# A change to a kernel

A Trainium2 kernel in Tile. Each change is traced through the code before it is run; then its result is given, and at the end why.

## The inputs

From the reference program:

~~~python
D_MODEL = 1024
BATCH = 1
SEQ = 512
DEPTH = 1
GRID_W = 64
CTX_LEN = 256
NA_HEADS = 8
NA_HEAD_DIM = 64
NA_WIN_ROWS = 8
NA_WIN_COLS = 16
GDN_HEADS = 4
GDN_HEAD_DIM = 128
GDN_CONV = 5
GDN_CHUNK = 64
D_FF = 2816
N_MOD = 9
ROPE_THETA = 10000.0
LN_EPS = 1e-6
NORM_EPS = 1e-6
DEEPNORM_ALPHA = (2 * DEPTH) ** 0.25
DEEPNORM_BETA = (8 * DEPTH) ** -0.25
NA_W = NA_HEADS * NA_HEAD_DIM
GDN_W = GDN_HEADS * GDN_HEAD_DIM
IN_SIZES = (NA_W, NA_W, NA_W, 3 * GDN_W, GDN_W, 2 * GDN_HEADS, 2 * GDN_HEADS, D_MODEL, D_MODEL)
kernel_name = 'hybrid_natten_gdn_macaron_dit_layer'
_drawn_inputs = setup_inputs
def setup_inputs(seed: int = 0) -> dict:
    key = jax.random.key(seed)
    ks = jax.random.split(key, 22)
    f32 = jnp.float32
    def nrm(k, shape, scale=1.0):
        return jax.random.normal(k, shape, f32) * scale
    n_in = sum(IN_SIZES)
    dt = jnp.exp(jax.random.uniform(ks[14], (DEPTH, 2, GDN_HEADS), f32, math.log(1e-3), math.log(1e-1)))
    return {
        'x': nrm(ks[0], (BATCH, SEQ, D_MODEL)),
        'c': nrm(ks[1], (BATCH, D_MODEL)),
        'ctx': nrm(ks[2], (BATCH, CTX_LEN, D_MODEL)),
        'c_ctx': nrm(ks[3], (D_MODEL,)),
        'w_ada': nrm(ks[4], (DEPTH, D_MODEL, N_MOD * D_MODEL), 0.5 * D_MODEL ** -0.5),
        'b_ada': nrm(ks[5], (DEPTH, N_MOD * D_MODEL), 0.02),
        'ln_g': 1.0 + nrm(ks[6], (DEPTH, 3, D_MODEL), 0.02),
        'ln_b': nrm(ks[7], (DEPTH, 3, D_MODEL), 0.02),
        'ffn1_w_in': nrm(ks[8], (DEPTH, D_MODEL, 2 * D_FF), D_MODEL ** -0.5),
        'ffn1_w_out': nrm(ks[9], (DEPTH, D_FF, D_MODEL), DEEPNORM_BETA * D_FF ** -0.5),
        'w_in': nrm(ks[10], (DEPTH, D_MODEL, n_in), D_MODEL ** -0.5),
        'na_rpb': nrm(ks[11], (DEPTH, NA_HEADS, 2 * NA_WIN_ROWS - 1, 2 * NA_WIN_COLS - 1), 0.1),
        'gdn_conv_w': nrm(ks[12], (DEPTH, GDN_CONV, 3 * GDN_W), GDN_CONV ** -0.5),
        'gdn_a_log': jnp.log(jax.random.uniform(ks[13], (DEPTH, 2, GDN_HEADS), f32, 1.0, 16.0)),
        'gdn_dt_bias': dt + jnp.log(-jnp.expm1(-dt)),
        'gdn_norm_w': 1.0 + nrm(ks[15], (DEPTH, GDN_HEAD_DIM), 0.02),
        'w_pa': nrm(ks[16], (DEPTH, NA_W, D_MODEL), NA_W ** -0.5),
        'w_pb': nrm(ks[17], (DEPTH, GDN_W, D_MODEL), GDN_W ** -0.5),
        'w_o': nrm(ks[18], (DEPTH, D_MODEL, D_MODEL), DEEPNORM_BETA * D_MODEL ** -0.5),
        'ffn2_w_in': nrm(ks[19], (DEPTH, D_MODEL, 2 * D_FF), D_MODEL ** -0.5),
        'ffn2_w_out': nrm(ks[20], (DEPTH, D_FF, D_MODEL), DEEPNORM_BETA * D_FF ** -0.5),
    }
def setup_inputs(seed=0):
    import zlib
    import numpy as np
    out = dict(_drawn_inputs(seed))
    spreads = {}
    factors = {'ctx': 5.743,
     'c_ctx': 3.452,
     'b_ada': 7.221,
     'na_rpb': 8.0,
     'gdn_a_log': 5.941,
     'gdn_dt_bias': 3.325,
     'gdn_norm_w': 8.0}
    for name, (base, spread) in spreads.items():
        noise = np.random.default_rng([zlib.crc32(name.encode()), seed]).standard_normal(out[name].shape)
        drawn = base * np.exp(spread * noise) if base else spread * noise
        out[name] = __import__('jax').numpy.asarray(drawn.astype(out[name].dtype))
    for name, factor in factors.items():
        out[name] = (out[name] * factor).astype(out[name].dtype)
    return out
~~~

## The kernel

This version passes the check below. Parts that the changes do not touch are left out, as marked.

~~~python
from contextlib import nullcontext
import math
from contextlib import ExitStack
import numpy as np
import concourse.bass as bass
import concourse.tile as tile
from concourse import mybir
F32 = mybir.dt.float32
F32R = mybir.dt.float32r
AF = mybir.ActivationFunctionType
ALU = mybir.AluOpType
AX = mybir.AxisListType.X
PSUM = bass.MemoryType.PSUM
DRAM = bass.MemoryType.DRAM
P = 128
D = 1024
KT = D // P
NX = 512
NCT = 256
NF = 22
HF = NF // 2
EPS = 1e-6
ALPHA = 2.0 ** 0.25
NEG = -1.0e30
NA_C0 = (0, 8, 24, 32)
FWD_CH = (0, 1, 2, 3, 4, 5)
BWD_CH = (1, 0, 5, 4, 3, 2)
MSTR = P * P + P
C_MF = 0
C_MB = 128
C_U = 256
C_L = 384
C_SL = 512
C_SF = 640
C_N = 768
SEC = {"qa": 0, "ka": 512, "va": 1024, "q": 1536, "k": 2048, "v": 2560, "z": 3072, "ab": 3584, "ga": 3600, "gb": 4624}
def _win_index():
    tiles, idx = [], {}
    for name, n in (("k", 4), ("v", 4), ("q", 4), ("va", 4), ("ka", 4), ("qa", 4), ("z", 4), ("ga", 8), ("gb", 8)):
        for m in range(n):
            idx[(name, m)] = len(tiles)
            tiles.append(SEC[name] + m * P)
    return tiles, idx
WIN_COLS, WIN_IDX = _win_index()
def body(ctx, tc, I, out, dbg=None):
    nc = tc.nc
    V, S, G, T = nc.vector, nc.scalar, nc.gpsimd, nc.tensor
    dbg = dbg or {}
    def pool(name, side="left", space=None):
        kw = dict(name=name, bufs=1, reuse_waits="tile")
        if space is not None:
            kw["space"] = space
        else:
            kw["side"] = side
        g = tc.tile_pool(**kw)
        st = ExitStack()
        p = st.enter_context(g)
        return p, st.close
    uid = [0]
    def tl(p, shape, tag, bufs=1, dt=F32):
        uid[0] += 1
        return p.tile(list(shape), dt, name=f"{tag}_{uid[0]}", tag=tag, bufs=bufs)
    def tt(e, o, a, b, op):
        e.tensor_tensor(o, a, b, op)
# ... lines 65 to 78 left out
    colc = tl(cp, [P, 72], "colc")
    marks = {}
    def rsqrt_eps(sp, src, n, scale=None, eng=G):
        ve = tl(sp, [P, n], f"ve{n}", 4)
        if scale is None:
            marks["ve"] = eng.tensor_scalar(ve[:], src, EPS, None, op0=ALU.add).ins
        else:
            G.tensor_scalar(ve[:], src, scale, EPS, op0=ALU.mult, op1=ALU.add)
        rs = tl(sp, [P, n], f"rs{n}", 4)
        G.tensor_tensor(rs[:], ve[:], mhalf[:, 0:n], ALU.pow)
        return rs
    def ln_stats(sp, src):
        st = tl(sp, [P, 2, 6], "bst", 4)
        V.bn_stats(st[:, 0, :], src[:, 0:512])
        V.bn_stats(st[:, 1, :], src[:, 512:1024])
        mv = tl(sp, [P, 2], "bmv", 4)
        V.bn_aggr(mv[:], st[:])
        return mv, rsqrt_eps(sp, mv[:, 1:2], 1, eng=V)
    def ln_norm(sp, dst, src, act=False, eng=V):
        mv, rs = ln_stats(sp, src)
        if act:
            nb = tl(sp, [P, 1], "nb", 4)
            marks["nb"] = V.tensor_scalar(nb[:], mv[:, 0:1], rs[:, 0:1], -1.0, op0=ALU.mult, op1=ALU.mult).ins
            marks["y"] = S.activation(dst, src[:], AF.Identity, bias=nb[:, 0:1], scale=rs[:, 0:1]).ins
        else:
            eng.tensor_scalar(dst, src[:], mv[:, 0:1], rs[:, 0:1], op0=ALU.subtract, op1=ALU.mult)
    def split(src, hi, lo, behind=()):
        with tc.issue_after(behind[0]) if behind and behind[0] else nullcontext():
            S.copy(hi, src)
        with tc.issue_after(behind[1]) if behind else nullcontext():
            marks["lo"] = V.tensor_tensor(lo, src, hi.bitcast(F32), ALU.subtract).ins
    def to_u(tp, pp, xn, uh, ul, c0, scale, shift, tag="u32", behind=()):
        u32 = tl(tp, [P, KT, P], tag)
        for hb in range(2):
# ... lines 113 to 119 left out
            ks = slice(hb * 4, hb * 4 + 4)
            split(u32[:, ks], uh[:, ks, c0:c0 + P], ul[:, ks, c0:c0 + P], behind)
        return u32
    class Stream:
        def __init__(self, wp, srcs, bufs, ahead):
            self.wp, self.srcs, self.bufs, self.ahead = wp, list(srcs), bufs, ahead
            self.q, self.i, self.extra, self.raw, self.behind = [], 0, {}, None, {}
        def fill(self, n):
            while len(self.q) < n and self.i < len(self.srcs):
                src, p, bufs, rp, rb = self.srcs[self.i], self.wp, self.bufs, self.wp, self.bufs
                if isinstance(src, tuple):
                    if src[1] not in self.extra:
                        return
                    p, bufs, rp, rb = self.extra[src[1]]
                    src = src[0]
                c = src.shape[-1]
                raw = self.raw() if self.raw else tl(rp, [P, D], "wr", rb)
                marks["raw"] = nc.sync.dma_start(raw[:, 0:c], src).ins
                hi = tl(p, [P, D], "wh", bufs, F32R)
                lo = tl(p, [P, D], "wl", bufs, F32R)
                split(raw[:, 0:c], hi[:, 0:c], lo[:, 0:c], self.behind.get(self.i, ()))
                self.q.append((hi, lo))
                self.i += 1
        def get(self, ahead=None):
            self.fill((self.ahead if ahead is None else ahead) + 1)
            return self.q.pop(0)
    def mm3(ps, wh, wl, uh, ul, nk=KT):
        for k in range(nk):
            mm3k(ps, wh, wl, uh, ul, k, nk)
    def mm3k(ps, wh, wl, uh, ul, k, nk=KT):
        a, b = wh[:, k * P:k * P + P], wl[:, k * P:k * P + P]
        T.matmul(ps, a, uh[:, k, :], start=(k == 0), stop=False)
        T.matmul(ps, a, ul[:, k, :], start=False, stop=False)
        marks["mm"] = T.matmul(ps, b, uh[:, k, :], start=False, stop=(k == nk - 1)).ins
    def down(pp, ws, hs, ntt, kl, pre=(), between=None, after=None, pieces=0, post=(), n=None):
        banks = [[tl(pp, [P, 512], "ps", 8) for _ in range(2)] for _ in range(ntt)]
        done = [0] * ntt
        def one(i, t, wh, wl, cols=((0, 0, 512), (1, 0, 512)), first=None, last=None):
            hh, hl = hs[i]
            if first is None:
                first, last = done[t] == 0, done[t] == nk - 1
                done[t] += 1
            sl = slice(t * P, (t + 1) * P)
            for j, (a, b) in enumerate(((hh, wh), (hh, wl), (hl, wh))):
                for d, c0, c1 in cols:
                    T.matmul(banks[t][d][:, c0:c1], a[:, sl], b[:, d * 512 + c0:d * 512 + c1], start=first and j == 0, stop=last and j == 2)
        nk = n or len(hs)
        n = nk - len(pre) - len(post)
# ... lines 168 to 177 left out
        if tail:
            for t in range(ntt):
                if pieces and t == ntt - 1:
                    n = 1024 // pieces
                    for c in range(0, 1024, n):
# ... lines 183 to 190 left out
    def to_row(t, pp, cols, row):
        ps = tl(pp, [8, P], "ps", 8)
        T.transpose(ps[:], cols, ident)
        S.activation(t[:], ps[:], AF.Copy, scale=0.5)
        nc.sync.dma_start(row, t[:])
    def bcast_row(dst, row):
        nc.sync.dma_start(dst[:], row.rearrange("k p -> (k p)")[None].broadcast_to([P, D]))
    def load_ln(p, i):
        g = tl(p, [P, D], "lng")
        b = tl(p, [P, D], "lnb")
        nc.sync.dma_start(g[:], I["ln_g"][i:i + 1, :].broadcast_to([P, D]))
        nc.sync.dma_start(b[:], I["ln_b"][i:i + 1, :].broadcast_to([P, D]))
        return g, b
    def post_ln(sp, t, g, b):
        mv, rs = ln_stats(sp, t)
        V.scalar_tensor_tensor(t[:], t[:], mv[:, 0:1], g[:], op0=ALU.subtract, op1=ALU.mult)
        marks["x2"] = V.scalar_tensor_tensor(t[:], t[:], rs[:, 0:1], b[:], op0=ALU.mult, op1=ALU.add).ins
    def ffn_unit(tp, pp, A, B, uh, ul, n, hh, hl):
        pa = tl(pp, [P, n], "ps", 8)
        pb = tl(pp, [P, n], "ps", 8)
        mm3(pa[:], A[0], A[1], uh, ul)
        mm3(pb[:], B[0], B[1], uh, ul)
        glu(tp, pa, pb, n, hh, hl)
    gated_by = [None]
    def glu(tp, pa, pb, n, hh, hl):
        s = tl(tp, [P, NX], "fs", 2)
        S.activation(s[:, 0:n], pa[:], AF.Silu)
        gated_by[0] = V.tensor_tensor(s[:, 0:n], s[:, 0:n], pb[:], ALU.mult).ins
        split(s[:, 0:n], hh[:, 0:n], hl[:, 0:n])
    def dot_cols(tp, raw, crow, col, c, alone=False):
        pr = raw if alone else tl(tp, [P, D], "adap")
        V.scalar_tensor_tensor(pr[:], raw[:], 1.0, crow, op0=ALU.mult, op1=ALU.mult, accum_out=col[:, c:c + 1])
    def spread_crow(pp, r, w):
        ps = [tl(pp, [P, 512], "ps", PSB[0]) for _ in range(2)]
        for d in range(2):
            T.matmul(ps[d][:], one_row[:], r[0:1, w, d * 512:(d + 1) * 512], start=True, stop=True)
        for d in range(2):
            S.activation(r[:, w, d * 512:(d + 1) * 512], ps[d][:], AF.Silu)
    def ada_gen(tps, raw_of, crow):
        for sec in range(2, 8):
            which = [(0, colx)] + ([(1, colc)] if sec < 5 else [])
            sl = slice(sec * 8, sec * 8 + 8)
            for k in range(KT):
                raw = raw_of[0]()
                nc.sync.dma_start(raw[:], I["w_adaT"][sec * KT + k])
                with tc.issue_after(marks["dot"]):
                    for w, col in which:
                        dot_cols(tps[0], raw, crow[:, w], col, sec * 8 + k, sec > 4)
# ... lines 239 to 245 left out
    def secs(col, s):
        return col[:, s * 8:s * 8 + 8]
    wp, close_wp = pool("w")
    WB = 2
# ... lines 250 to 254 left out
    CX = 384
# ... lines 256 to 269 left out
    def raw1():
        raws[0] += 1
        k = raws[0] % 5
        return tl(tp, [P, D], "wr") if k == 0 else tl(tp, [P, D], "ra", 2) if k > 2 else tl(wp, [P, D], "wr", WB)
    def rows(w, ks):
        return [w[k * P:(k + 1) * P, :] for k in ks]
    def tok_src(kind, t):
        return I["x" if kind == "x" else "ctx"][t * P:(t + 1) * P, :]
    xn = {"x": [], "c": []}
    def modulate_k(pp, kind, k):
# ... lines 280 to 291 left out
        S.activation(u32, ps[:], AF.Identity, bias=col[:, k:k + 1], scale=col[:, 8 + k:9 + k])
        split(u32, uh[:, k, c0:c0 + n], ul[:, k, c0:c0 + n])
    def order1():
        t = lambda fs: [I["up1"][2 * f + j] for f in fs for j in range(2)]
        dn = lambda a, b: rows(I["dn1"], range(a, b))
        o = t(range(F0, N1)) + t(range(N1)) + dn(0, N1) + dn(0, N1 - 2)
        return [(w, "x") if j % 3 == 1 else w for j, w in enumerate(o)]
    def h_x():
        h = tl(hxp, [P, 2, NX], "hx", N1, F32R)
        return h[:, 0], h[:, 1]
    def h_c():
        h = tl(hcp, [P, 2, NCT], "hc", N1, F32R)
        return h[:, 0], h[:, 1]
# ... lines 305 to 307 left out
    PSB = [2]
# ... lines 309 to 321 left out
    def start_f(f):
        for j in range(2):
            raw = raw0[j]
            nc.sync.dma_start(raw, I["up1"][2 * f + j])
            if 2 * f + j < 3:
                hi, lo = [(tl(wp, [P, D], n, WB, F32R) if 2 * f + j < 2 else tl(wx, [P, D], n, 1, F32R))[:] for n in ("wh", "wl")]
            else:
                hi, lo = [tl(hxp, [P, 2, NX], "hx", N1, F32R)[:].rearrange("p a n -> p (a n)") for _ in range(2)]
            split(raw, hi, lo)
            w0.append((hi, lo))
            acc0.append(tl(pp0, [P, NX], "acc", 2 * F0))
    def start_mm(i, k):
        (wh, wl), ps, sl = w0[i], acc0[i][:], slice(k * P, (k + 1) * P)
        T.matmul(ps, wh[:, sl], uxh[:, k, :], start=(k == 0), stop=False)
        T.matmul(ps, wh[:, sl], uxl[:, k, :], start=False, stop=False)
        T.matmul(ps, wl[:, sl], uxh[:, k, :], start=False, stop=(k == KT - 1))
    for k in range(KT):
# ... lines 339 to 341 left out
        for i in range(len(w0)):
            for kk in range(0 if k < F0 and i >= 2 * k else k, k + 1):
                start_mm(i, kk)
    hx, hc = [], []
# ... lines 346 to 363 left out
    def rows_out(p, tag, bufs):
        while rows_due:
            to_row(tl(p, [P, 512], tag, bufs)[0:8, 0:P], pp, *rows_due.pop(0))
    def ada_step(n=1, behind="lo"):
        marks["dot"] = marks[behind]
        for _ in range(n):
            next(ada, None)
# ... lines 371 to 377 left out
    def sums(k):
        a, b, c, d = ur[k][:, 0], ur[k][:, 1], ur[k + 4][:, 0], ur[k + 4][:, 1]
        for o, i0, i1 in ((a, b, a), (b, d, b), (d, d, a), (c, c, d)):
            V.tensor_tensor(o, i0, i1, ALU.subtract)
        split(b, uh[:, k, L1], ul[:, k, L1])
        for i, t in ((5, a), (6, d), (4, c)):
            trow[i, k] = r = row_tile(F32R)
            split(t, r[:, 0], r[:, 1])
    close_st0()
    hcp, close_hcp = pool("hc1", "right")
# ... lines 388 to 395 left out
    def t_sums(j):
        if j < 4:
            with tc.issue_after(marks["lo"]):
                sums(j)
        else:
            ada_step()
        if j == 0:
            load_g(0)
    class Seven:
        def __init__(self, f):
            self.f, self.w = f, {}
            self.ra, self.rb = tl(tp, [P, D], "ra", 2), tl(wp, [P, D], "wr", WB)
            nc.sync.dma_start(self.ra[:], I["up1"][2 * f])
            nc.sync.dma_start(self.rb[:], I["up1"][2 * f + 1])
        def keep(self, src, hi, lo, ns):
            split(src, hi, lo)
            for j, n in enumerate(ns):
                c = slice(512 * j, 512 * j + 512)
                self.w[n] = hi[:, c], lo[:, c]
        def prep_a(self):
            self.keep(self.ra[:], tl(wx, [P, D], "wh", 1, F32R)[:], tl(wx, [P, D], "wl", 1, F32R)[:], (1, 2))
        def prep_s(self):
            s, rb = sraw[0], self.rb
            V.tensor_tensor(s[:, 0:512], rb[:, 0:512], rb[:, 512:], ALU.add)
            V.tensor_tensor(s[:, 512:D], s[:, 0:512], self.ra[:, 0:512], ALU.subtract)
            self.keep(s[:, 0:D], tl(wp, [P, D], "wh", WB, F32R)[:], tl(wp, [P, D], "wl", WB, F32R)[:], (5, 6))
        def prep_3(self):
            s = sraw[0]
            V.tensor_tensor(s[:, D:], self.ra[:, 512:], s[:, 512:D], ALU.subtract)
            self.keep(s[:, D:], tl(tp, [P, 512], "fs", 2, F32R)[:], tl(tp, [P, 512], "fs", 2, F32R)[:], (3,))
        def prep_b(self):
            ra, rb = self.ra, self.rb
            V.tensor_tensor(rb[:, 0:512], ra[:, 0:512], rb[:, 0:512], ALU.subtract)
            self.keep(rb[:], tl(wp, [P, D], "wh", WB, F32R)[:], tl(wp, [P, D], "wl", WB, F32R)[:], (7, 4))
        def product(self, i):
            ps = tl(pp, [P, CX], "ps", 8)
            wh, wl = self.w[i]
            for k, (mh, ml) in enumerate(moved[i]):
                a, b = wh[:, k * P:(k + 1) * P], wl[:, k * P:(k + 1) * P]
                T.matmul(ps[:], a, mh, start=k == 0, stop=False)
                T.matmul(ps[:], a, ml, start=False, stop=False)
                T.matmul(ps[:], b, mh, start=False, stop=k == 3)
            return ps[:]
        def run(self, r):
# ... lines 440 to 459 left out
            V.tensor_tensor(c21, c21, self.product(4), ALU.add)
            marks["h"] = V.tensor_tensor(c1[:], c1[:], c2[:], ALU.mult).ins
            nc.gpsimd.dma_start(hd[self.f - N1].rearrange("p (a n) -> p a n", a=2), c1[:])
            if r:
# ... lines 464 to 466 left out
    def load_g(w):
        g[:] = [tl(tp, [P, 512], "fs", 2) for _ in range(2)]
        row = gates[(w, 2)].rearrange("k p -> (k p)")[None]
        for d in range(2):
            nc.sync.dma_start(g[d][:], row[:, d * 512:(d + 1) * 512].broadcast_to([P, 512]))
# ... lines 472 to 490 left out
    NHX = 9
# ... lines 492 to 498 left out
    def raw2():
        raws2[0] += 1
        return tl(tp, [P, D], "wr") if raws2[0] % 2 else tl(sgp, [P, D], "wr")
# ... lines 502 to 519 left out
    def evac1(p, banks, acc, out, g):
        out_sum, nm = tl(p, [P, 2], "os", 6), tl(p, [P, 1], "nm", 6)
        for d in range(2):
            sl = slice(d * 512, (d + 1) * 512)
            h = tl(p, [P, 512], "h1", 2)
            V.tensor_tensor(h[:], banks[d][:], g[:, sl], ALU.mult)
            V.scalar_tensor_tensor(out[:, sl], h[:], 1.0, acc[:, sl], op0=ALU.mult, op1=ALU.add, accum_out=out_sum[:, d:d + 1])
        V.tensor_scalar(nm[:], out_sum[:, 0:1], out_sum[:, 1:2], -1.0 / D, op0=ALU.add, op1=ALU.mult)
        return nm
    def spread(p, src, nm):
        sq = tl(p, [P, D], "sq")
        ss = tl(p, [P, 1], "ss", 4)
        S.activation(sq[:], src[:], AF.Square, bias=nm[:, 0:1], accum_out=ss[:, 0:1])
        return rsqrt_eps(p, ss[:, 0:1], 1, 1.0 / D)
# ... lines 534 to 550 left out
    def u2(p, pp, kind, t, y):
        uh, ul, col = (uxh, uxl, colx) if kind == "x" else (uch, ucl, colc)
        to_u(p, pp, y, uh, ul, t * P, secs(col, 4), secs(col, 3))
    wp2, close_wp2 = pool("w1b")
    NT = 4
# ... lines 556 to 561 left out
    def h_load(t, src):
        nc.sync.dma_start(t[:, 1].bitcast(F32), src)
        split(t[:, 1].bitcast(F32), t[:, 0], t[:, 1])
        return t[:, 0], t[:, 1]
    def h_split(n):
        while len(hx) < min(n, N2):
            hx.append(h_load(tl(hxp, [P, 2, NX], "hx", NHX, F32R), hd[len(hx), :, 0:NX]))
    def h_split_c(n):
        while len(hc) < min(n, N2):
            hc.append(h_load(tl(hcp, [P, 2, NCT], "hc", N2, F32R), hd[len(hc), :, NX:]))
    def h_next(j):
        h_split(j + 7)
        h_split_c(2 * j + 2)
        if j > 3:
            with tc.issue_after(marks["raw"]):
                nc.sync.dma_start(accx[j - 4][:], accd[j - 4])
        ada_step(ADA3[j])
# ... lines 579 to 603 left out
    def between(j):
        if j in FIN1:
            t = FIN1.index(j)
            u2(fc, pp, "x", t, finish1(fc, "x", t, accx[t], nms[t]))
    def after(t, j, banks):
        if j == NT - 1:
            nms.append(evac1(lp, banks, x1c[t], x1c[t], gc))
# ... lines 611 to 615 left out
    FILLS = [(n, 0) for n in ("qa", "ka", "va")] + [(n, m) for m in range(8) for n in ("ga", "gb")]
# ... lines 617 to 619 left out
    src = [I["wab"] if n == "ab" else I["w" + n][m] if n in ("pa", "pb") else I["win"][WIN_IDX[(n, m)]] for n, m in order]
    ws2 = Stream(wp, [(w, "a") if j < 24 and j % 3 == 2 else w for j, w in enumerate(src)], WB, 2)
    ws2.fill(2)
    close_wp2()
# ... lines 624 to 638 left out
    def win_w(name, m):
        assert next(names) == (name, m)
        return ws.get()
    def win_x(w, halves=1):
        px = tl(pm, [P, NX], *PMB)
        n = NX // halves
        for i in range(halves):
            mm3(px[:, i * n:(i + 1) * n], w[0], w[1], uxh[:, :, i * n:(i + 1) * n], uxl[:, :, i * n:(i + 1) * n])
        return px
    def win_c(w):
        pc = tl(pm, [P, NCT], *PMB)
        mm3(pc[:], w[0], w[1], uch, ucl)
        return pc
    def fill_spill(p, name, m, dst, parts=1):
        w = win_w(name, m)
        px = tl(pm, [P, NX], *PMB)
        for k in range(KT):
            if k and k % (KT // parts) == 0:
                yield
            mm3k(px[:], w[0], w[1], uxh, uxl, k)
# ... lines 659 to 697 left out
    NR = 3
# ... lines 699 to 761 left out
    def conv(px, pc, j):
        C = tl(ga_, [P, 772], "convc", 2)
        R = convr[cvn[0] % NR]
# ... lines 765 to 774 left out
    def to_tok(C, lo, n):
        ps = tl(pg, [P, n, P], "pg", 5)
        for t in range(n):
            T.transpose(ps[:, t, :], C[:, lo + t * P:lo + (t + 1) * P], ident)
        return ps
    def l2n(ps, dst, n):
        sq = tl(ga_, [P, 4, P], "sq", 2)
        S.activation(sq[:, 0:n], ps[:], AF.Square)
        ss = tl(ga_, [P, 4], "ss", 2)
        V.tensor_reduce(ss[:, 0:n], sq[:, 0:n], AX, ALU.add)
        rs = rsqrt_eps(ga_, ss[:, 0:n], n)
        V.tensor_tensor(dst, ps[:], rs[:, :, None].to_broadcast([P, n, P]), ALU.mult)
    def rot(kn, dst):
        t1 = tl(ga_, [P, 4, P], "t1")
        t2 = tl(ga_, [P, 4, P], "t2")
        V.tensor_tensor(t1[:], kn[:], rope[:, 0], ALU.mult)
        kv = kn[:].rearrange("p t (a h f) -> p (t a) h f", a=2, h=2)
        sv = rope[:, 1].rearrange("p t (a h f) -> p (t a) h f", a=2, h=2)
        tv = t2[:].rearrange("p t (a h f) -> p (t a) h f", a=2, h=2)
        V.tensor_tensor(tv[:, :, 0], kv[:, :, 1], sv[:, :, 0], ALU.mult)
        V.tensor_tensor(tv[:, :, 1], kv[:, :, 0], sv[:, :, 1], ALU.mult)
        G.tensor_tensor(dst, t1[:], t2[:], ALU.add)
    def unit_k(h):
        w = win_w("k", h)
        C = conv(win_x(w), win_c(w), 4 + h)
# ... lines 800 to 812 left out
    def unit_v(h):
        w = win_w("v", h)
        C = conv(win_x(w), win_c(w), 8 + h)
        yield
        for c0, lo, n in ((0, 0, 2), (2, 260, 4)):
            ps = to_tok(C, lo, n)
            S.copy(vtok[h][:, c0:c0 + n], ps[:])
    def unit_q(h):
        C = conv(win_x(win_w("q", h)), None, h)
        yield
        ps = to_tok(C, 260, 4)
        kn = tl(ga_, [P, 4, P], "kn", 2)
        l2n(ps, kn[:], 4)
        rot(kn, kn[:])
        yield
        ps = tl(pg, [P, 4, P], "pg", 5)
        for t in range(4):
            T.transpose(ps[:, t, :], kn[:, t, :], ident)
        S.activation(qT[h][:], ps[:], AF.Copy, scale=128.0 ** -0.5)
    def unit_kc(m):
        pc = win_c(win_w("ka", m))
        c = tl(ga_, [P, NCT], "vsc", 2)
        S.copy(c[:], pc[:])
        nc.sync.dma_start(kcd[m], c[:])
        yield
    def unit_vc(m):
        pc = win_c(win_w("va", m))
        c = tl(ga_, [P, NCT], "vsc", 2)
        S.copy(c[:], pc[:])
        yield
        ps = tl(pg, [P, 2, P], "pg", 5)
        for q in range(2):
            T.transpose(ps[:, q, :], c[:, q * P:(q + 1) * P], ident)
        t = tl(ga_, [P, 2, P], "vcs")
        V.tensor_copy(t[:], ps[:])
        nc.sync.dma_start(vcd[m], t[:])
# ... lines 849 to 858 left out
    next(units[0])
    with tc.issue_after(marks["mm"]):
        T.matmul(tl(pp, [P, 512], "ps", 8)[:, 0:64], uxh[:, 0, 0:P], uxh[:, 0, 0:64], start=True, stop=True)
    u2(fc, pp, "c", 1, ys[1])
# ... lines 863 to 884 left out
    RATE = {"g": (2, 3.0, 0.7), "l": (7.2,), "i": (1.5, 0, 0), "s": (0.7, 0.9, 0.5)}
    NBT, NAT, NT6, NTT = 8, 8, 1, 2
    last = [None]
    def mm(*a, **k):
        last[0] = T.matmul(*a, **k).ins
    def mt(*a):
        last[0] = T.transpose(*a).ins
    def fill_steps():
        dst = {"qa": qad, "ka": kad, "va": vad, "ga": gad, "gb": gbd}
        for n, m in FILLS:
            for _ in fill_spill(spool[0], n, m, dst[n], FS):
                done[0] += 1
                yield
    fills, due = fill_steps(), [0.0]
    def turn(kind, i):
        due[0] += RATE[kind][i]
        while due[0] >= 1:
            due[0] -= 1
            with tc.issue_after(last[0]):
                next(fills, None)
    def mats_of(s):
        return [(0, FWD_CH[s], 0), (0, FWD_CH[s], 1), (1, BWD_CH[s], 0), (1, BWD_CH[s], 1)]
# ... lines 907 to 933 left out
    def decay_place(s, p):
        if s == 2 or s < 2 and p == 1:
            a = 2 * (s == 2)
            return oaccs[p if s == 2 else s][:, a:a + 2].rearrange("p a b c -> p (a b) c")
        return tl(gb_, [P, 4, P], "Dt", 2)[:]
    def gram(p, s, bd, g):
# ... lines 940 to 942 left out
        for m, (d, c, i) in enumerate(mats):
            msk = cst[:, (C_MF if d == 0 else C_MB):][:, 0:P]
            with tc.issue_after(marks["At" if s > 3 else "Bt"]) if s > 1 else nullcontext():
                V.scalar_tensor_tensor(Dt[:, m], Dt[:, m], gcum[:, d, s, 2 * p + i:2 * p + i + 1], msk, op0=ALU.subtract, op1=ALU.add)
        S.activation(Dt[:], Dt[:], AF.Exp)
        Bt, At = tl(gq, [P, 4, P], "Bt", NBT), None
        for n, t in enumerate(products(p, s)):
            if n == 0:
                for m, (d, c, i) in enumerate(mats):
                    b = V.scalar_tensor_tensor(Bt[:, m], t[m] if s == 1 else t[:, m], beta[:, d, s, 2 * p + i:2 * p + i + 1], Dt[:, m], op0=ALU.mult, op1=ALU.mult)
                if s < 2:
                    marks["Bt"] = b.ins
                nc.sync.dma_start(bass.AP(bd.tensor, bd.offset + g * MSTR, [[P, P], [4 * MSTR, 4], [1, P]]), Bt[:])
            else:
                At = tl(gq, [P, 4, P], "At", NAT)
                a = V.tensor_tensor(At[:], t[:], Dt[:], ALU.mult)
                if s < 4:
                    marks["At"] = a.ins
        return Bt, At
    def base_inverse(bd, rd):
        L = tl(gb_, [P, 32, 32], "L")
# ... lines 964 to 988 left out
    def inverse(bi, st, rd, Bts):
# ... lines 990 to 1006 left out
        py = tl(pgq, [P, 4, 32], "pi", 2)
# ... lines 1008 to 1012 left out
        Y = tl(gq, [P, 4, 32], "Y2", 2)
# ... lines 1014 to 1032 left out
        py = tl(pgq, [P, 4, 64], "pi", 2)
# ... lines 1034 to 1049 left out
    def bc4(t, s, p):
        return t[:, :, s, 2 * p:2 * p + 2, None].to_broadcast([P, 2, 2, P])
    def v4(t):
        return t.rearrange("p (d i) c -> p d i c", d=2)
# ... lines 1054 to 1077 left out
            kt = tl(gq, [P, 4, P], "ktail")
            for m, (d, c, i) in enumerate(mats):
                S.activation(kt[:, m], ktok[2 * p + i][:, c], AF.Copy, scale=etg[:, d, s, 2 * p + i:2 * p + i + 1])
            ps = tl(pgq, [P, 4, P], "pc", 2)
            for m in range(4):
                mm(ps[:, m, :], kt[:, m], vn[:, m], start=True, stop=True)
            turn("s", s // 2)
            Sn = tl(gq, [P, 4, P], f"S{p}", 2)
            if Sst is None:
                V.tensor_copy(Sn[:], ps[:])
            else:
                for m, (d, c, i) in enumerate(mats):
                    V.scalar_tensor_tensor(Sn[:, m], Sst[:, m], egt[:, d, s, 2 * p + i:2 * p + i + 1], ps[:, m], op0=ALU.mult, op1=ALU.add)
        if s >= 2:
            o1 = tl(pgq, [P, 4, P], "pc", 2)
            for m, (d, c, i) in enumerate(mats):
                mm(o1[:, m, :], qT[2 * p + i][:, c - 2], Sst[:, m], start=True, stop=True)
            turn("s", s // 2)
            ot = tl(gq, [P, 4, P], "otmp")
            V.tensor_tensor(v4(ot[:]), v4(o1[:]), bc4(eg, s, p), ALU.mult)
            o2 = tl(pgq, [P, 4, P], "pc", 2)
            for m in range(4):
                mm(o2[:, m, :], At[:, m], vn[:, m], start=True, stop=True)
            turn("s", s // 2)
            if s < 4:
                V.tensor_tensor(oacc[:, cf - 2], ot[:, 0:2], o2[:, 0:2], ALU.add)
                V.tensor_tensor(oacc[:, cb - 2], ot[:, 2:4], o2[:, 2:4], ALU.add)
            else:
                V.tensor_tensor(ot[:], ot[:], o2[:], ALU.add)
                G.tensor_tensor(oacc[:, cf - 2], oacc[:, cf - 2], ot[:, 0:2], ALU.add)
                G.tensor_tensor(oacc[:, cb - 2], oacc[:, cb - 2], ot[:, 2:4], ALU.add)
        return Sn
    def gdn_out(p):
        oacc = oaccs[p]
        for t2 in range(2):
            o = oacc[:, 2 * t2:2 * t2 + 2].rearrange("p t i c -> p (t i) c")
            sq = tl(gq, [P, 4, P], "r", 2)
            S.activation(sq[:], o, AF.Square)
            ss = tl(gq, [P, 4], "ss", 2)
            V.tensor_reduce(ss[:], sq[:], AX, ALU.add)
            rs = rsqrt_eps(gq, ss[:], 4, 1.0 / 128.0)
            V.tensor_tensor(o, o, rs[:, :, None].to_broadcast([P, 4, P]), ALU.mult)
        for i in range(2):
            ps = tl(pgq, [P, 4, P], "pc", 2)
            for t in range(4):
                mt(ps[:, t, :], oacc[:, t, i, :], ident)
            o = tl(gq, [P, 4, P], "vn", 2)[:].rearrange("p t c -> p (t c)")
            S.activation(o, ps[:].rearrange("p t c -> p (t c)"), AF.Copy, scale=nw[:, 0:1])
            nc.sync.dma_start(obd[2 * p + i], o)
    Sst = [None, None]
    res, rds, inv = {}, {}, {}
    def grams(bi):
        bd = tl(dp, [16 * MSTR], f"bd{bi}")[:]
        rds[bi] = tl(dp, [64, 1024], f"rd{bi}")[:]
        for j in (0, 2, 1, 3) if bi == 0 else range(4):
            res[(bi, j)] = gram(j % 2, 2 * bi + j // 2, bd, 2 * (j % 2) + j // 2)
        return base_inverse(bd, rds[bi])
    def step(gen, n=8):
        for _ in range(n):
            next(gen, None)
    def inv_of(bi, st):
        inv[(bi, 2 * st)], inv[(bi, 2 * st + 1)] = inverse(bi, st, rds[bi], [res[(bi, 2 * st + p)][0] for p in range(2)])
    def scan_of(bi, j):
        p = j % 2
        Sst[p] = scan_step(p, 2 * bi + j // 2, inv[(bi, j)], res[(bi, j)][1], Sst[p])
    for _ in range(N0 * FS):
        next(fills)
    step(grams(0))
    base = grams(1)
    turn("l", 0)
    inv_of(0, 0)
    step(base, 4)
    inv_of(0, 1)
    step(base)
    scan_of(0, 0)
    scan_of(0, 1)
    base = grams(2)
    scan_of(0, 2)
    step(base, 2)
    scan_of(0, 3)
    step(base, 2)
    inv_of(1, 0)
    step(base, 2)
    scan_of(1, 0)
    step(base)
    close_gb()
    ne, close_ne = pool("ne", "right")
    def att_load(p, m, behind=(None, None)):
        qk = []
        for n, c, src in (("qa", NX, qad), ("ka", NX, kad), ("kc", NCT, kcd)):
            hi, lo = tl(p, [P, c], n + "h", 1, F32R), tl(p, [P, c], n, 1, F32R)
            nc.sync.dma_start(lo[:].bitcast(F32), src[m])
            with tc.issue_after(behind[0]) if behind[0] else nullcontext():
                S.copy(hi[:], lo[:].bitcast(F32))
            G.tensor_tensor(lo[:], lo[:].bitcast(F32), hi[:].bitcast(F32), ALU.subtract)
            qk.append((hi[:], lo[:]))
        bias = tl(p, [P, 3, 2, 256], "bias")
        nc.sync.dma_start(bias[:], I["na_bias"][:, :, 2 * m:2 * m + 2, :].rearrange("t p h k -> p t h k"))
        va = tl(p, [P, NX], "va")
        nc.sync.dma_start(va[:], vad[m])
        w = tl(p, [P, 4, 8, 32], "vst")
        pv = va[:].rearrange("p (r c) -> p r c", c=64)
        with tc.issue_after(behind[1]) if behind[1] else nullcontext():
            for b in range(4):
                S.copy(w[:, b], pv[:, :, NA_C0[b]:NA_C0[b] + 32])
        return *qk, bias, w
    ready = att_load(ne, 0)
    scan_of(1, 1)
    inv_of(1, 1)
    inv_of(2, 0)
    scan_of(1, 2)
    scan_of(1, 3)
    inv_of(2, 1)
    for j in range(4):
        scan_of(2, j)
    for p in range(2):
        gdn_out(p)
    if "ob" in dbg:
        nc.sync.dma_start(dbg["ob"].rearrange("p m t -> m p t"), obd)
    while done[0] < (len(FILLS) - NLATE) * FS or done[0] % FS:
        next(fills)
    close_gq()
    close_gd()
    close_pgq()
    close_pm()
    pm, close_pm = pool("pmc", space=PSUM)
    pg, close_pg = pool("pgc", space=PSUM)
    PMB[:] = "pm", 1
    np_, close_npj = pool("nproj")
    oah = tl(np_, [P, 4, NX], "oah", 1, F32R)
    oal = tl(np_, [P, 4, NX], "oal", 1, F32R)
    obh = tl(np_, [P, 4, NX], "obh", 1, F32R)
    obl = tl(np_, [P, 4, NX], "obl", 1, F32R)
    yb = tl(np_, [P, KT, NX], "yb")
    na_, close_na = pool("na")
    def att_values(w):
        wf = w[:].rearrange("p b r c -> p b (r c)")
        vw = tl(na_, [P, 4, 2, P], "vw", 2)
        for hb in range(2):
            ps = tl(pg, [P, 4, P], "pt", 2)
            for q in range(4):
                b, kt = hb * 2 + q // 2, q % 2
                T.transpose(ps[:, q, :], wf[:, b, kt * P:(kt + 1) * P], ident)
            V.tensor_copy(vw[:, hb * 2:hb * 2 + 2].rearrange("p b k c -> p (b k) c"), ps[:])
        return vw
    def attend(m, qa, ka, kc, bias, w, between):
        vc = tl(na_, [P, 2, P], "vc", 2)
        nc.sync.dma_start(vc[:], vcd[m])
        po = tl(pg, [P, 4, P], "po", 1)
        dg = [tl(na_, [P, NX], "z", 2)[:].rearrange("p (b i c) -> p b i c", b=2, i=2) for _ in range(2)]
        for b in range(4):
            pts = []
            sc = tl(pg, [P, 2, 512], "sc", 2)
            for o, k in ((0, [t.rearrange("p (r c) -> p r c", c=64)[:, :, NA_C0[b]:NA_C0[b] + 32] for t in ka]), (256, kc)):
                for j, (u, v) in enumerate(((0, 0), (0, 1), (1, 0))):
                    for i in range(2):
                        r = slice(i * 64, i * 64 + 64)
                        last = T.matmul(sc[:, i, o:o + 256], qa[u][r, b * P:(b + 1) * P], k[v][r], start=j == 0, stop=j == 2, tile_position=(i * 64, 0))
            between(m, b, last.ins)
            V.tensor_tensor(sc[:, :, 0:256], sc[:, :, 0:256], bias[:, (0, 1, 1, 2)[b]], ALU.add)
            nm = tl(na_, [P, 2], "nm", 4)
            V.tensor_reduce(nm[:], sc[:], AX, ALU.max, negate=True)
            pr = tl(na_, [P, 2, 512], "pr", 2)
            sm = tl(na_, [P, 2], "sm", 4)
            for i in range(2):
                S.activation(pr[:, i], sc[:, i], AF.Exp, bias=nm[:, i:i + 1], accum_out=sm[:, i:i + 1])
            marks["rec"] = V.reciprocal(sm[:], sm[:]).ins
            for i in range(2):
                G.tensor_scalar(dg[b // 2][:, b % 2, i], ident, sm[:, i:i + 1], None, op0=ALU.mult)
            for i in range(2):
                pt = tl(pg, [P, 4, P], "pt", 2)
                for q in range(4):
                    T.transpose(pt[:, q, :], pr[:, i, q * P:(q + 1) * P], ident)
                pT = tl(na_, [P, 4, P], "pT", 4)
                marks["pT", b] = S.copy(pT[:], pt[:]).ins
                pts.append(pT)
            if b == 0:
                vw = att_values(w)
            if m == 0:
                ob_part(b)
            for q in range(4):
                for i, pT in enumerate(pts):
                    f = slice(i * 64, i * 64 + 64)
                    vv = vw[:, b, q, f] if q < 2 else vc[:, q - 2, f]
                    T.matmul(po[f, b, :], vv, pT[:, q, :], start=(q == 0), stop=(q == 3), tile_position=(0, i * 64))
        ri = tl(pg, [P, 4, P], "pt", 2)
        for b in range(4):
            for i in range(2):
                T.matmul(ri[i * 64:i * 64 + 64, b, :], ones[:], dg[b // 2][:, b % 2, i], start=True, stop=True, tile_position=(0, i * 64))
        rv = tl(na_, [P, NX], "ob", 2)[:].rearrange("p (b c) -> p b c", b=4)
        S.copy(rv, ri[:])
        oa = tl(na_, [P, NX], "oa", 2)
        rc = lambda t: t.rearrange("p b (r c) -> p r b c", c=16)
        V.tensor_tensor(oa[:].rearrange("p (r b c) -> p r b c", b=4, c=16), rc(po[:]), rc(rv), ALU.mult)
        if "oa" in dbg:
            nc.sync.dma_start(dbg["oa"][:, m], oa[:])
        split(oa[:], oah[:, m], oal[:, m])
    def ob_load(m):
        nc.sync.dma_start(yb[:, m], obd[m])
        nc.sync.dma_start(yb[:, 4 + m], zd[m])
    def ob_split(m, b):
        split(yb[:, m], obh[:, m], obl[:, m], (marks["pT", b], marks["rec"]))
    def ob_part(b):
        if b:
            ob_split(b - 1, b)
        with tc.issue_after(marks["rec"]):
            V.scalar_tensor_tensor(yb[:, b], yb[:, 4 + b], 0.5, yb[:, b], op0=ALU.mult, op1=ALU.mult)
        if b == 3:
            ob_split(3, 3)
    spool[0] = na_
    def gated(name, gd, m, oh, ol):
        wh, wl = win_w(name, m)
        gt = tl(np_, [P, NX], "gt", 2)
        nc.sync.dma_start(gt[:], gd[m])
        ps = tl(pm, [P, NX], *PMB)
        mm3(ps[:], wh, wl, oh, ol, 4)
        return gt, ps
    pbs = iter(range(8))
    SLOTS = ((1, 0), (1, 1), (1, 3), (2, 1), (2, 3), (3, 0), (3, 2), (3, 3))
    def between(m, b, scores):
        if m == 0:
            ob_load(b)
        if m == 3:
            wso.fill(b + 1)
        if (m, b) in SLOTS:
            with tc.issue_after(scores):
                j = next(pbs)
                gt, ps = gated("pb", gbd, j, obh, obl)
                V.scalar_tensor_tensor(yb[:, j], gt[:], 1.0, ps[:], op0=ALU.add, op1=ALU.mult)
    for m in range(4):
        if m == 3:
            close_ne()
            close_ux()
            h2a, close_h2a = pool("h2a", "right")
            wb, close_wb = pool("w3", "right")
            wso = Stream(wp, [(w, k) if k else w for w, k in zip(rows(I["w_o"], range(KT)), ("b", "b", "b", "b", "o", "o", "o", ""))], WB, 1)
            wso.extra = {"b": (wb, 4, np_, 2)}
        attend(m, *ready, between)
        if m == 0:
            for _ in fills:
                pass
        if m < 3:
            ready = att_load((na_, ne)[m % 2], m + 1, (marks["pT", 1], marks["pT", 2]) if m == 0 else (None, None))
    close_na()
    close_pg()
    close_pm()
    pm, close_pm = pool("pmd", space=PSUM)
    PMB[:] = "pm", 4
    NH = 4
    yp, close_yp = pool("yp", "right")
    yh = tl(yp, [P, KT, NX], "yh", 1, F32R)
    yl = tl(yp, [P, KT, NX], "yl", 1, F32R)
    wo, close_wo = pool("wo", "right")
    wso.extra["o"] = (wo, 3, np_, 2)
    for m in range(8):
        wso.fill(min(4 + (m + 1) // 2, 7))
        gt, ps = gated("pa", gad, m, oah, oal)
        V.scalar_tensor_tensor(gt[:], gt[:], 1.0, ps[:], op0=ALU.add, op1=ALU.mult)
        G.tensor_tensor(yb[:, m], yb[:, m], gt[:], ALU.add)
        split(yb[:, m], yh[:, m], yl[:, m])
    close_npj()
    close_pm()
    pp, close_pp = pool("pp3", space=PSUM)
    x2d = tl(dp, [4, P, D], "x2d")
    up, close_up = pool("u3")
    tl(up, [P, 16], "gap")
    uxh = tl(up, [P, KT, NX], "uxh", 1, F32R)
    uxl = tl(up, [P, KT, NX], "uxl", 1, F32R)
    tl(up, [P, 48], "gap2")
    lp, close_lp = pool("l3")
    gx = tl(lp, [P, D], "gx")
    bcast_row(gx, gates[(0, 5)])
    lng, lnb = load_ln(lp, 1)
    def finish2(t, banks):
        x2 = tl(lp, [P, D], "xr", 2)
        nc.gpsimd.dma_start(x2[:], x1d[t])
        for d in range(2):
            sl = slice(d * 512, (d + 1) * 512)
            h = tl(lp, [P, 512], "h1")
            V.tensor_tensor(h[:], banks[d][:], gx[:, sl], ALU.mult)
            V.scalar_tensor_tensor(x2[:, sl], x2[:, sl], ALPHA, h[:], op0=ALU.mult, op1=ALU.add)
        post_ln(lp, x2, lng, lnb)
        if "x2" in dbg:
            nc.sync.dma_start(dbg["x2"][t * P:(t + 1) * P, :], x2[:])
        y = tl(lp, [P, D], "y1", 2)
        ln_norm(lp, y[:], x2, act=True)
        nc.scalar.dma_start(x2d[t], x2[:])
        return y
    u32s = {}
    def u3(t, y):
        u32s[t] = to_u(lp if t < 3 else lp2, pp, y, uxh, uxl, t * P, secs(colx, 7), secs(colx, 6),
                       behind=(None, norms[3]["ve"]) if t == 2 else ())
    def u3_sums():
        lo, hi = slice(0, 4), slice(4, 8)
        us = []
        for t in (2, 3):
            sl = slice((t - 2) * P, (t - 1) * P)
            a, b = tl(lp, [P, D], "y1", 2)[:].rearrange("p (k c) -> p k c", k=KT), u32s[t]
            V.tensor_tensor(a, uxh[:, :, sl].bitcast(F32), uxl[:, :, sl].bitcast(F32), ALU.add)
            for o, i0, i1 in ((a[:, lo], b[:, lo], a[:, lo]), (b[:, lo], b[:, hi], b[:, lo]), (b[:, hi], b[:, hi], a[:, lo]), (a[:, hi], a[:, hi], b[:, hi])):
                V.tensor_tensor(o, i0, i1, ALU.subtract)
            us.append((sl, a, b))
        for sl, a, b in us:
            for src, (h, l) in ((a, t14), (b[:], t32)):
                split(src, h[:, :, sl], l[:, :, sl])
    ys, norms = [], []
    def after(t, j, banks):
        if j == KT - 1:
            ys.append(finish2(t, banks))
            norms.append(dict(marks))
        if t > 1 and j == JU:
            u3(t - 2, ys[t - 2])
    JU, FU = 2, (1, 3)
    down(pp, wso, [(yh[:, k], yl[:, k]) for k in range(KT)], 4, KT, after=after)
    close_wo()
    close_yp()
    up2, close_up2 = pool("t3", "right")
    tl(up2, [P, 16], "gap")
    t14 = [tl(up2, [P, KT, NX // 2], n, 1, F32R) for n in ("t14h", "t14l")]
    t32 = [tl(up2, [P, KT, NX // 2], n, 1, F32R) for n in ("t32h", "t32l")]
    tl(up2, [P, 48], "gap2")
    wc, close_wc = pool("w4", "right")
    lp2, close_lp2 = pool("l3b")
    hs = []
    key = lambda j: "" if j in (0, 5) else "b" if j < 5 else "c"
    src = [I["up2"][i] for i in range(2 * NH)]
    ws = Stream(wp, [(w, key(j)) if key(j) else w for j, w in enumerate(src)], WB, 2)
    ws.extra = {"b": (wb, 4, wp, WB), "c": (wc, 2, wp, WB)}
    ws.behind = {j: (norms[t]["y"], norms[u][m]) for j, t, u, m in ((2, 1, 2, "nb"), (3, 1, 2, "nb"), (4, 2, 3, "x2"), (5, 2, 3, "x2"), (6, 2, 3, "nb"), (7, 2, 3, "nb"))}
    def h2(p, n):
        hs.append((tl(p, [P, NX], "hh", n, F32R), tl(p, [P, NX], "hl", n, F32R)))
        return hs[-1]
    w0 = []
    hh0 = [h2(h2a, NH) for _ in range(NH)]
    for i in range(2):
        sl = slice(256 * i, 256 * i + 256)
        for f, h in enumerate(hh0):
            if i == 0:
                w0.append((ws.get(), ws.get(2 * NH - 2 - 2 * f)))
                if f in FU:
                    u3(2 + FU.index(f), ys[2 + FU.index(f)])
            ffn_unit(lp, pp, *w0[f], uxh[:, :, sl], uxl[:, :, sl], 256, h[0][:, sl], h[1][:, sl])
            if i and f == 0:
                with tc.issue_after(gated_by[0]):
                    u3_sums()
    close_wc()
    close_lp2()
    close_lp()
    tp, close_tp = pool("t2")
    sw, close_sw = pool("sw")
    def blocks(f):
        ra, rb = tl(wp, [P, D], "wr", WB), tl(sw, [P, D], "rb", 2)
        nc.sync.dma_start(rb[:], I["up2"][2 * f + 1])
        nc.sync.dma_start(ra[:], I["up2"][2 * f])
        a11, a12, a21, a22 = ra[:, 0:512], ra[:, 512:1024], rb[:, 0:512], rb[:, 512:1024]
        s, sl, sh = [tl(sw, [P, 3, 512], n, b, d) for n, b, d in (("s", 1, F32), ("sl", 2, F32R), ("sh", 2, F32R))]
        V.tensor_tensor(s[:, 0], a21, a22, ALU.add)
        V.tensor_tensor(s[:, 1], s[:, 0], a11, ALU.subtract)
        G.tensor_tensor(a21, a11, a21, ALU.subtract)
        V.tensor_tensor(s[:, 2], a12, s[:, 1], ALU.subtract)
        ah, al = tl(wp, [P, D], "wh", WB, F32R), tl(wp, [P, D], "wl", WB, F32R)
        bh, bl = tl(sw, [P, D], "bh", 2, F32R), tl(sw, [P, D], "bl", 2, F32R)
        split(ra[:], ah[:], al[:])
        split(s[:, 0], sh[:, 0], sl[:, 0])
        split(s[:, 1:], sh[:, 1:], sl[:, 1:])
        split(rb[:], bh[:], bl[:])
        S_ = lambda j: (sh[:, j], sl[:, j])
        H_ = lambda h, l, j: (h[:, 512 * j:512 * j + 512], l[:, 512 * j:512 * j + 512])
        return {1: H_(ah, al, 0), 2: H_(ah, al, 1), 3: S_(2), 4: H_(bh, bl, 1), 5: S_(0), 6: S_(1), 7: H_(bh, bl, 0)}
    half = lambda hl, k0, c0: [t[:, k0:k0 + 4, c0:c0 + 256] for t in hl]
    moved = {1: half((uxh, uxl), 0, 0), 2: half((uxh, uxl), 4, 0), 3: half((uxh, uxl), 4, 256),
             4: half(t14, 4, 0), 5: half(t14, 0, 0), 6: half(t32, 4, 0), 7: half(t32, 0, 0)}
    def product(w, i, ps):
        (wh, wl), (uh, ul) = w[i], moved[i]
        for k in range(4):
            a, b = wh[:, k * P:(k + 1) * P], wl[:, k * P:(k + 1) * P]
            T.matmul(ps[:], a, uh[:, k], start=k == 0, stop=False)
            T.matmul(ps[:], a, ul[:, k], start=False, stop=False)
            T.matmul(ps[:], b, uh[:, k], start=False, stop=k == 3)
    hc = [tl(h2a, [P, NX], "hr", 2)[:] for _ in range(2)]
    def seven(w):
        sn = tl(tp, [P, 4, 256], "sn", 2)
        def made(i):
            ps = tl(pp, [P, 256], "ps", 8)
            product(w, i, ps)
            return ps[:]
        c11, c12, c21, c22 = [sn[:, j] for j in range(4)]
        p = made(1)
        S.copy(c11, p)
        p2, p5 = made(2), made(5)
        S.copy(c22, p5)
        V.tensor_tensor(c21, c11, made(6), ALU.add)
        V.tensor_tensor(c11, c11, p2, ALU.add)
        V.tensor_tensor(c12, c21, c22, ALU.add)
        V.tensor_tensor(c12, c12, made(3), ALU.add)
        V.tensor_tensor(c21, c21, made(7), ALU.add)
        G.tensor_tensor(c22, c21, c22, ALU.add)
        S.activation(sn[:, 0:2], sn[:, 0:2], AF.Silu)
        V.tensor_tensor(c21, c21, made(4), ALU.add)
        V.tensor_tensor(whole().rearrange("p (a n) -> p a n", a=2), sn[:, 0:2], sn[:, 2:4], ALU.mult)
    def whole():
        if not hc:
            c = tl(wb, [P, D], "wh" if len(hs) // 2 % 2 else "wl", 4)
            hc.extend((c[:, 0:NX], c[:, NX:]))
        hs.append(hc.pop(0))
        return hs[-1]
    def plain(f):
        w = []
        for j, (rp, rn, p, n) in enumerate(((wp, "wr", wp, ("wh", "wl")), (sw, "rb", sw, ("bh", "bl")))):
            raw = tl(rp, [P, D], rn, 2)
            nc.sync.dma_start(raw[:], I["up2"][2 * f + j])
            w.append([tl(p, [P, D], x, 2, F32R) for x in n])
            split(raw[:], *[x[:] for x in w[-1]])
        return w
    def eight(w):
        pa, pb = tl(pp, [P, NX], "ps", 8), tl(pp, [P, NX], "ps", 8)
        mm3(pa[:], *w[0], uxh, uxl)
        mm3(pb[:], *w[1], uxh, uxl)
        s = tl(tp, [P, 2 * NX], "sn", 2)
        S.activation(s[:, 0:NX], pa[:], AF.Silu)
        V.tensor_tensor(whole(), s[:, 0:NX], pb[:], ALU.mult)
    take = lambda f: (eight, plain(f)) if (f - NH) % 6 == 5 else (seven, blocks(f))
    ready = [take(NH), take(NH + 1)]
    for f in range(NH, NF):
        do, w = ready.pop(0)
        do(w)
        if f + 2 < NF:
            ready.append(take(f + 2))
    close_sw()
    close_tp()
    close_up2()
    close_up()
    wd, close_wd = pool("w5")
    hd, close_hd = pool("h3")
    lp, close_lp = pool("l4")
    gx = tl(lp, [P, D], "gx")
    lng, lnb = load_ln(lp, 2)
    arow = tl(lp, [P, D], "arow")
    ws = Stream(wp, [(w, "d") if j % 6 > 1 else w for j, w in enumerate(rows(I["dn2"], range(NF)))], WB, 2)
    ws.extra = {"d": (wd, 4, wp, WB)}
    raw = hs[NH:]
    hs[NH:] = []
    def between(j):
        for h in raw[2 * j:2 * j + 2]:
            split(h, *[t[:] for t in h2(hd, 13)])
        if j == 4:
            nc.sync.dma_start(arow[:], sild.broadcast_to([P, D]))
        if 4 < j < 13:
            c = 59 + j
            raw8 = tl(lp, [P, D], "x2", 2)
            with tc.issue_after(marks["raw"]):
                nc.sync.dma_start(raw8[:], I["w_adaT"][c])
            dot_cols(lp, raw8, arow[:], colx, c, True)
        if j == 13:
            V.tensor_tensor(colx[:, 64:72], colx[:, 64:72], bcol[:, 64:72], ALU.add)
            V.tensor_scalar(colx[:, 64:72], colx[:, 64:72], 0.5, None, op0=ALU.mult)
            nc.gpsimd.dma_start(gates[(0, 8)].rearrange("k p -> p k"), colx[:, 64:72])
            nc.gpsimd.dma_start(gx[:], gates[(0, 8)].rearrange("k p -> (k p)")[None].broadcast_to([P, D]))
    PIECES = 2
# ... lines 1537 to 1568 left out
def _consts():
    i = np.arange(P)
    c = np.zeros((P, C_N), np.float32)
    c[:, C_U:C_U + P] = i[:, None] <= i[None, :]
    c[:, C_L:C_L + P] = i[:, None] >= i[None, :]
    c[:, C_MF:C_MF + P] = np.where(i[:, None] <= i[None, :], 0.0, NEG)
    c[:, C_MB:C_MB + P] = np.where(i[:, None] >= i[None, :], 0.0, NEG)
    c[P - 1, C_SL:C_SL + P] = 1.0
    c[0, C_SF:C_SF + P] = 1.0
    return c
def _rope():
    f = (10000.0 ** (-np.arange(32, dtype=np.float32) / np.float32(32))).astype(np.float32)
    t = np.arange(NX)
    pos = np.stack([t // 64, t % 64], -1).astype(np.float32)
    ang = (pos[:, :, None] * f).astype(np.float32)
    cos, sin = np.cos(ang), np.sin(ang)
    C = np.stack([cos, cos], 2).reshape(NX, P)
    Sg = np.stack([-sin, sin], 2).reshape(NX, P)
    r = np.stack([C, Sg]).astype(np.float32)
    return np.ascontiguousarray(r.reshape(2, 4, P, P).transpose(2, 0, 1, 3))
def _mtiles(w):
    K, N = w.shape
    return w.reshape(K // P, P, N // P, P).transpose(2, 1, 0, 3).reshape(N // P, P, K)
def _na_bias(rpb):
    h = rpb.shape[0]
    o = np.full((3, P, h, 8, 32), np.float32(NEG), np.float32)
    rq, cq = np.arange(P) // 16, np.arange(P) % 16
    for ty, b in enumerate((0, 1, 3)):
        w = 16 * b + cq
        st = np.clip(w - 8, 0, 48)
        for p in range(P):
            js = np.arange(st[p], st[p] + 16)
            o[ty, p][:, :, js - NA_C0[b]] = rpb[:, 7 - rq[p]:15 - rq[p], :][:, :, js - w[p] + 15]
    return o.reshape(3, P, h, 256)
# ... lines 1603 to 1635 left out
def kernel(**inputs):
# ... lines 1637 to 1640 left out
    for name, a in layout(inputs).items():
        arrays[f"in_{name}_dram"] = a
        I[name] = nc.dram_tensor(f"in_{name}_dram", a.shape, mybir.dt.from_np(a.dtype), kind="ExternalInput").ap()
    out = nc.dram_tensor("out_0_dram", (NX, D), F32, kind="ExternalOutput").ap()
    with tile.TileContext(nc, schedule_with_timeline_sim=True) as tc:
        with ExitStack() as ctx:
            body(ctx, tc, I, out)
    r = _run(nc, [arrays], core_ids=[0])
    return r.results[0]["out_0_dram"].reshape(1, NX, D)
~~~

## The check

Each version is built for the chip and then run in the instruction-level simulator with its race detector on. The run must end, and the outputs must be finite and agree with the reference within bounds. A version can fail by a data race, a semaphore race, a deadlock, NaN or inf, wrong values, a read of memory that it has not written, or a refusal by the build. The simulator fills memory that was never written with NaN and refuses most reads of bytes that still belong to an earlier tile. Tile gives a tile its slot at its first write; tiles of one tag take their slots in the order in which the code first writes them, while other ready work may be reordered; a deadlock over slots is found when the kernel is built. The race detector takes semaphore waits and drains, with what follows from them, as order. Queue order serves between TensorE's matmuls and transposes, except in the row-tile case below; on another engine it does not order a compute instruction's write after an earlier compute instruction's read, whatever the distance. It also counts as data races, when nothing orders them, two engines on one PSUM bank and 32-partition quadrant, reads included; two matmuls from different row tiles of one tiling mode into one bank and quadrant; and two Pool instructions in which different Q7 cores both read or both write the same 16 partitions, the cores being counted from each operand's start partition. A wait on an engine's compute instruction covers its earlier compute instructions. Most reads of SBUF or PSUM bytes last written under another tensor's name are refused, padding included.

## Change 1, to the kernel above

~~~diff
--- before.py
+++ after.py
@@ -1275,15 +1275,14 @@
     def ob_load(m):
         nc.sync.dma_start(yb[:, m], obd[m])
         nc.sync.dma_start(yb[:, 4 + m], zd[m])
-    def ob_split(m, b):
-        split(yb[:, m], obh[:, m], obl[:, m], (marks["pT", b], marks["rec"]))
     def ob_part(b):
-        if b:
-            ob_split(b - 1, b)
-        with tc.issue_after(marks["rec"]):
-            V.scalar_tensor_tensor(yb[:, b], yb[:, 4 + b], 0.5, yb[:, b], op0=ALU.mult, op1=ALU.mult)
-        if b == 3:
-            ob_split(3, 3)
+        for m in (2 * b - 4, 2 * b - 3):
+            if 0 <= m < 4:
+                split(yb[:, m], obh[:, m], obl[:, m], (marks["pT", 2], marks["rec"]))
+        for m in (2 * b - 2, 2 * b - 1):
+            if 0 <= m < 4:
+                with tc.issue_after(marks["rec"]):
+                    V.scalar_tensor_tensor(yb[:, m], yb[:, 4 + m], 0.5, yb[:, m], op0=ALU.mult, op1=ALU.mult)
     spool[0] = na_
     def gated(name, gd, m, oh, ol):
         wh, wl = win_w(name, m)
@@ -1295,8 +1294,9 @@
     pbs = iter(range(8))
     SLOTS = ((1, 0), (1, 1), (1, 3), (2, 1), (2, 3), (3, 0), (3, 2), (3, 3))
     def between(m, b, scores):
-        if m == 0:
-            ob_load(b)
+        if m == 0 and b < 2:
+            ob_load(2 * b)
+            ob_load(2 * b + 1)
         if m == 3:
             wso.fill(b + 1)
         if (m, b) in SLOTS:
@@ -1317,7 +1317,7 @@
             for _ in fills:
                 pass
         if m < 3:
-            ready = att_load((na_, ne)[m % 2], m + 1, (marks["pT", 1], marks["pT", 2]) if m == 0 else (None, None))
+            ready = att_load((na_, ne)[m % 2], m + 1, (marks["pT", 1] if m == 0 else None, marks["pT", 2 - m] if m < 2 else None))
     close_na()
     close_pg()
     close_pm()
~~~

### Trace

1. The hunks, in order.
 - `ob_split` is removed. `ob_part(b)` now splits `m in (2*b-4, 2*b-3)` and gates `m in (2*b-2, 2*b-1)`, each kept to 0..3. It touches `yb`, `obh` and `obl`, and the anchors `marks["pT", 2]` and `marks["rec"]`.
 - `between` loads `ob_load(2*b)` and `ob_load(2*b+1)` for `m == 0 and b < 2`. It touches `yb[:, 0:8]`, `obd` and `zd`.
 - The `att_load` call passes other anchors: m=0 gives (pT1, pT2), m=1 gives (None, pT1), m=2 gives (None, None). It touches the order of the ScalarE copies into `vst`.
 No tile, tag, pool, shape or PSUM bank is added.

2. Loads by hand. `between(m, b, last.ins)` runs once per b inside `attend`, after the score matmuls. In attend(0):
 - b=0 runs `ob_load(0)` and `ob_load(1)`, which write `yb[:, 0]`, `yb[:, 4]`, `yb[:, 1]` and `yb[:, 5]`.
 - b=1 runs `ob_load(2)` and `ob_load(3)`, which write `yb[:, 2]`, `yb[:, 6]`, `yb[:, 3]` and `yb[:, 7]`.
 - b=2 and b=3 load nothing.
 All eight columns are written, each once, the same set as the four old calls.

3. Gates and splits by hand. `if m == 0: ob_part(b)` follows the `pT` copies of the same b.
 - b=0: split candidates -4, -3 and gate candidates -2, -1 are all refused by `0 <= m < 4`.
 - b=1: split -2, -1 refused; gate 0 and 1.
 - b=2: split 0 and 1; gate 2 and 3.
 - b=3: split 2 and 3; gate 4 and 5 refused.
 Each of 0..3 is loaded, then gated once, then split once. The gate at b=1 reads `yb[:, 0]`, `yb[:, 4]`, `yb[:, 1]` and `yb[:, 5]`, loaded at b=0. The gate at b=2 reads columns 2, 6, 3 and 7, loaded at b=1. The split at b=2 reads columns gated at b=1, because the split loop of b=2 concerns 0 and 1 while its gate loop concerns 2 and 3. The split at b=3 reads those gated at b=2. No column is read ungated and none is gated twice.

4. Are the anchors defined, and are they this head pair's? `marks["pT", b] = S.copy(pT[:], pt[:]).ins` is set in the `for i` loop before `ob_part(b)`. The first use of `marks["pT", 2]` is in `ob_part(2)`, after b=2 set it; `ob_part(3)` finds the same one. `marks["rec"]` is set by the reciprocal of the current b. No key is missing, and both instructions are traced before the ones ordered behind them.

5. Does an anchor hit the right engine? `split` opens `issue_after(behind[0])` around `S.copy(hi, src)`, and pT is an `S.copy`: ScalarE on ScalarE. `issue_after(behind[1])` surrounds `V.tensor_tensor`, and `rec` is a `V.reciprocal`: VectorE on VectorE. The gate is a VectorE instruction behind `rec`. The edges only place instructions on a queue; data order must come from Tile's tracked accesses. For `yb[:, m]` those are DMA write, VectorE read and write, ScalarE read, VectorE read, all through the tile `yb`, and Tile generates the waits for each.

6. Could two loads that finish in either order give a race? The four DMAs of b=0 write disjoint columns of `yb`. The Trainium skill's DMA page says two DMAs through one engine are not ordered, so the read of DRAM after its write matters: `obd[2 * p + i]` is written by `gdn_out`'s `nc.sync.dma_start(obd[2 * p + i], o)`. Both calls of `gdn_out` are traced before `attend`, so the DRAM dependency is on earlier instructions through the same `obd`, and Tile waits on the completion. All four entries exist there (p in 0, 1 and i in 0, 1), so loading 2 and 3 one or two blocks sooner reads nothing not yet traced. The lines that write `zd` are left out. Between the new and old places of `ob_load(2)` and `ob_load(3)`, in attend(0) at b=1 to 3, nothing printed advances `fills`, and `FILLS` names only qa, ka, va, ga and gb. No writer of `zd` is therefore passed by the move.

7. Is the memory of `yb` free then? `yb` is one tile in `np_`, bufs 1. Its first write is still `ob_load(0)` at b=0, so its slot is taken at the same point and the waits on the earlier pools' tiles belong to that point. The moved loads write other columns of the same tile.

8. Later readers and writers of `obh`, `obl` and `yb`. `SLOTS` begins at (1, 0), so `gated("pb", gbd, j, obh, obl)` is traced after all of attend(0), when `obh[:, 0:4]` and `obl[:, 0:4]` have been split. `V.scalar_tensor_tensor(yb[:, j], gt[:], ...)` then overwrites `yb[:, j]`: j=0 the column that ScalarE reads in the split. That is a write after a read across engines, which Tile covers; j=4..7 overwrite z columns read by the VectorE gates, likewise tracked. The number of `next(pbs)` calls is unchanged, eight for eight.

9. Could the new order close a cycle? At b=2 the chain is: gate of 0 and 1 behind `rec` of b=1, split copy behind `pT` of b=2, split subtraction behind `rec` of b=2 and the copy. At b=3 the copies of 2 and 3 stand behind `pT` of b=2 and need the gate that stands behind `rec` of b=2. Every edge points to something traced earlier. The splits and gates take no rotating slot, so no `pt`, `sc` or `pT` slot is held by them. The loads wait on `gdn_out`, which needs nothing from `attend`. No cycle appears.

10. The third hunk. For m=1 the call goes to `(na_, ne)[1]`, that is `ne`, with `behind[0]` None and `behind[1]` = `marks["pT", 1]` of attend(1). The four copies `S.copy(w[:, b], pv[...])` are queued after that copy. Could attend(1) up to its pT1 need this `vst`? attend(1) uses the `ready` loaded into `na_`, and the `ne` tile `vst` was last read by attend(0)'s `att_values`. attend(2) is the consumer and is traced later. So the edge blocks nothing upstream of itself, and bufs 1 of `vst` in `ne` is freed by transposes of attend(0).

11. For m=0 the tuple is (pT1, pT2) as before. For m=2 both are None, which `if behind[0] else nullcontext()` and its twin take. The conditional expressions bind inside the tuple, so `*qk, bias, w` still comes back.

12. Engine legality: no new operand form; same shapes [P, 512], all at partition 0, no PSUM operand. The PSUM users, `sc`, `pt`, `po`, `ri` and `ps`, keep their tiles and row tiles. `marks["lo"]` changes value with each split, but the printed users of it later in the kernel are none; `norms` reads `ve`, `y`, `nb` and `x2`. `ob_split` has no remaining printed caller.

13. Weighing. No fault was found. The riskiest access is the gate of `yb[:, 2]` and `yb[:, 3]` at b=2 and the split of them at b=3, closed by `ob_load(2 * b)` and `ob_load(2 * b + 1)` at b=1 and by tracked dependencies on `yb`. The values are the same arithmetic on the same columns in a different queue order. The forecast is a pass, with a small remainder for the left-out scheduling lines.

Verdict before the run: it passes the check (chance of passing: 94 in 100).

### Result

The version passed the check.

## Why change 1 passed

A near version read memory that it had not written, or went out of bounds:

~~~text
RuntimeError: Attempt to read data for sbuf tensor yb_1758_9566 (id: 1352) accessed memory that's potentially conflicting with
  - qT_978_5227 (line 62, 
~~~

From that version to this one:

~~~diff
--- before.py
+++ after.py
@@ -1277,9 +1277,9 @@
         nc.sync.dma_start(yb[:, 4 + m], zd[m])
     def ob_part(b):
+        for m in (2 * b - 4, 2 * b - 3):
+            if 0 <= m < 4:
+                split(yb[:, m], obh[:, m], obl[:, m], (marks["pT", 2], marks["rec"]))
         for m in (2 * b - 2, 2 * b - 1):
             if 0 <= m < 4:
-                split(yb[:, m], obh[:, m], obl[:, m], (marks["pT", b], marks["rec"]))
-        for m in (2 * b, 2 * b + 1):
-            if m < 4:
                 with tc.issue_after(marks["rec"]):
                     V.scalar_tensor_tensor(yb[:, m], yb[:, 4 + m], 0.5, yb[:, m], op0=ALU.mult, op1=ALU.mult)
@@ -1295,6 +1295,7 @@
     SLOTS = ((1, 0), (1, 1), (1, 3), (2, 1), (2, 3), (3, 0), (3, 2), (3, 3))
     def between(m, b, scores):
-        if m == 0:
-            ob_load(b)
+        if m == 0 and b < 2:
+            ob_load(2 * b)
+            ob_load(2 * b + 1)
         if m == 3:
             wso.fill(b + 1)
~~~

It holds because every column of `yb` is loaded before a gate reads it. `ob_load(2 * b)` and `ob_load(2 * b + 1)` at b=0 and b=1 write columns 0, 4, 1, 5, then 2, 6, 3, 7. The gates follow one block later: `ob_part(1)` takes 0 and 1, `ob_part(2)` takes 2 and 3. `between(m, b, last.ins)` is also traced before `ob_part(b)` within a block. The splits come one block after the gates.

The near version still had `ob_load(b)` while its gate loop ran over `(2 * b, 2 * b + 1)`. At b=0 only columns 0 and 4 were loaded, yet the gate for m=1 read `yb[:, 1]` and `yb[:, 5]`. Those bytes had no write under `yb`'s name, and the message names `qT` as conflicting with a read of `yb`. The message does not print the instruction. The gates of 2 and 3 at b=1 read unloaded columns too, since only 0, 4, 1 and 5 were loaded by then; the gate for m=1 is the first of these reads in the trace.

The paired loads alone would have closed this: with them, b=0 loads 0 and 1 before gating them (not run). The later gate alone would not: `ob_load(b)` would leave column 3 unloaded at b=2 (not run). The deciding rule, that most reads of bytes last written under another tensor's name are refused, comes from the check and the message. On a chip the same early read would take stale bytes.

The trace in hindsight. The forecast was right. Steps 2 and 3 decided it, by running b through 0 to 3 and matching each gated column to its load. Step 6 leaves one move unnamed: `ob_load(1)` also moves, from b=1 to b=0, and its argument about `gdn_out` and `fills` covers that too. Steps 6 and 13 note left-out lines, the writers of `zd` and the scheduling; the pass settles both for the simulator. The pass also settles the build-time doubt of step 9 about a cycle.

To carry over. When loads into column slices of one tile and the operations on them are regrouped, list for each trip which columns are loaded and which are read, and check that each read column was written under that tile's name by an earlier traced load.
